# A change to a kernel

A Trainium2 kernel in raw Bass for eight cores. Each change is traced through the code before it is run; then its result is given, and at the end why.

## The inputs

From the reference program:

~~~python
D_MODEL = 2048
BATCH = 1
SEQ = 512
DEPTH = 1
CHUNK = 64
MIX_WIDTH = D_MODEL
HG_HEADS = 8
HG_HEAD_DIM = 128
HG_WIDTH = HG_HEADS * HG_HEAD_DIM
ATT_HEADS = 8
ATT_HEAD_DIM = 128
ATT_WIDTH = ATT_HEADS * ATT_HEAD_DIM
LEFT_CHUNKS = 8
BAND = (LEFT_CHUNKS + 1) * CHUNK
REL_CLIP = 128
D_FF = 5632
CONV_WIDTH = 3
PLE_DIM = 256
EPS = 1e-6
IN_SPLITS = (HG_WIDTH, HG_WIDTH, HG_WIDTH, HG_WIDTH, ATT_WIDTH, ATT_WIDTH, ATT_WIDTH)
IN_COLS = sum(IN_SPLITS)
kernel_name = "hybrid_hgrn2_chunkattn_convffn_ple"
_drawn_inputs = setup_inputs
def setup_inputs(seed: int = 0) -> dict:
    key = jax.random.key(seed)
    ks = jax.random.split(key, 20)
    f32 = jnp.float32
    nrm = lambda k, shape, s: jax.random.normal(k, shape, f32) * s
    return {
        "x": nrm(ks[0], (BATCH, SEQ, D_MODEL), 1.0),
        "p": nrm(ks[1], (DEPTH, BATCH, SEQ, PLE_DIM), 1.0),
        "norm_mix": 1.0 + nrm(ks[2], (DEPTH, D_MODEL), 0.02),
        "w_in": nrm(ks[3], (DEPTH, D_MODEL, IN_COLS), D_MODEL ** -0.5),
        "lb_logits": nrm(ks[4], (DEPTH + 1, HG_WIDTH), 0.5),
        "hg_norm": 1.0 + nrm(ks[5], (DEPTH, HG_HEAD_DIM), 0.02),
        "rel_bias": nrm(ks[6], (DEPTH, ATT_HEADS, 2 * REL_CLIP + 1), 0.5),
        "w_out": nrm(ks[7], (DEPTH, MIX_WIDTH, D_MODEL), MIX_WIDTH ** -0.5),
        "norm_ffn": 1.0 + nrm(ks[8], (DEPTH, D_MODEL), 0.02),
        "w_up": nrm(ks[9], (DEPTH, D_MODEL, 2 * D_FF), D_MODEL ** -0.5),
        "conv_w": nrm(ks[10], (DEPTH, CONV_WIDTH, 2 * D_FF), CONV_WIDTH ** -0.5),
        "conv_b": nrm(ks[11], (DEPTH, 2 * D_FF), 0.02),
        "w_down": nrm(ks[12], (DEPTH, D_FF, D_MODEL), D_FF ** -0.5),
        "norm_ple": 1.0 + nrm(ks[13], (DEPTH, D_MODEL), 0.02),
        "w_ple_gate": nrm(ks[14], (DEPTH, D_MODEL, D_MODEL), D_MODEL ** -0.5),
        "w_ple_proj": nrm(ks[15], (DEPTH, PLE_DIM, D_MODEL), PLE_DIM ** -0.5),
        "final_norm": 1.0 + nrm(ks[16], (D_MODEL,), 0.02),
    }
def setup_inputs(seed=0):
    import zlib
    import numpy as np
    out = dict(_drawn_inputs(seed))
    spreads = {}
    factors = {'norm_mix': 4.549,
     'hg_norm': 5.919,
     'norm_ffn': 12.469,
     'conv_b': 12.382,
     'norm_ple': 200.0,
     'final_norm': 24.528,
     'p': 8.0,
     'w_ple_gate': 8.0,
     'w_ple_proj': 8.0}
    for name, (base, spread) in spreads.items():
        noise = np.random.default_rng([zlib.crc32(name.encode()), seed]).standard_normal(out[name].shape)
        drawn = base * np.exp(spread * noise) if base else spread * noise
        out[name] = __import__('jax').numpy.asarray(drawn.astype(out[name].dtype))
    for name, factor in factors.items():
        out[name] = (out[name] * factor).astype(out[name].dtype)
    return out
~~~

## The kernel

This version passes the check below. Parts that the changes do not touch are left out, as marked.

~~~python
from contextlib import ExitStack
import concourse.bass as bass
from concourse import mybir
F32 = mybir.dt.float32
F32R = mybir.dt.float32r
U32 = mybir.dt.uint32
ALU = mybir.AluOpType
ACT = mybir.ActivationFunctionType
AX = mybir.AxisListType
CORES = 8
P = 128
S = 512
D = 2048
KT = D // P
HEADS = 8
OWN = S // CORES
HALO = 2
T = OWN + HALO
ST = S // P
HIST = S - P
Q0 = P - T
FFT = 5632 // P
# ... lines 23 to 25 left out
LEVELS = 8
GH = 4
# ... lines 28 to 42 stand in the diff
OF = []
_own = [(_kind, _c, _k) for _kind, _c in OWN_PARTS for _k in range(8)]
for (_kind, _h), _follow in zip([(_kind, _h) for _kind in "KF" for _h in range(HEADS)],
                                [(0, 0), (0, 4), (4, 0)] + [(2, 2), (3, 2), (2, 3)] * 2 + [(2, 2), (3, 2), (3, 0)] + [(0, 0)] * 4):
    for _k in range(2):
        OF.append((_kind, _h, _k))
        OF += [_own.pop(0) for _ in range(_follow[_k])]
assert not _own
for _kind, _count, _halves in [
        ("V", 4, 8),
        ("O", DC, KT // 2),
        ("U", 2 * UC, KT // 2),
        ("D", DC, FFT // 2),
        ("G", DC, KT // 2)]:
    for _c in range(_count):
        OF += [(_kind, _c, _k) for _k in range(_halves)]
        if (_kind, _c) == ("D", 0):
            OF += [("E", _e, _k) for _e in range(DC) for _k in range(PK // 2)]
FIRST, LAST = {}, {}
for _n, (_kind, _c, _) in enumerate(OF):
# ... lines 63 to 69 stand in the diff
    while left > 0:
        n += 1
# ... lines 72 to 75 left out
AQ_T = [at for kind, at, _ in OWN_TURNS if kind == "AQ"]
SC_AT, PT_AT = [], []
for _h in range(HEADS):
    SC_AT.append(max([LAST["K", _h] + 2, AQ_T[_h // GH] + 1] + [x + 2 for x in SC_AT[-1:]]))
    PT_AT.append(max([step_after(SC_AT[-1], 3.5)] + [x + 1 for x in PT_AT[-1:]]))
# ... lines 81 to 85 left out
H_SQUARED = [LAST["O", DC - 1] + 4, LAST["D", DC - 1] + 1]
H_TURN = {}
for _r, _kind in enumerate("OD"):
# ... lines 89 to 95 stand in the diff
    return ap.rearrange("p (b two m) -> p b two m", two=2, m=m)[:, :, 1, :]
def build(nc, xT, x_own, gains, w_all, lb_logits, hg_gain, bias_rows, halo_flag, conv, pT, masks, eye,
          gain_rows, outT):
    with ExitStack() as ctx:
        def sem(name):
            return ctx.enter_context(nc.semaphore(name))
        cursor = [(nc.sbuf_base + 63) // 64 * 64]
        def put(name, shape, dt=F32):
            size = 4
            for d in shape[1:]:
                size *= d
# ... lines 107 to 115 stand in the diff
        conv_c = put("conv_c", [P, 2 * FFT, 4])
        ones = put("ones", [P, P])
# ... lines 118 to 134 left out
        window_end, cursor[0] = cursor[0], window_at
        gain_row = put("gain_row", [P, D // 2])
        assert cursor[0] <= window_end
        cursor[0] = window_end
# ... lines 139 to 145 left out
        cursor[0] = score_at
        own_tok = [put(f"own_tok{i}", [P, S]) for i in range(2)]
        cursor[0] = score_at
# ... lines 149 to 154 left out
        cursor[0] = head_at
# ... lines 156 to 160 left out
        cursor[0] = score_at
        tap = [[put(f"tap{half}_{i}", [P, 4, OWN]) for i in range(3)] for half in range(2)]
# ... lines 163 to 167 left out
        assert cursor[0] <= head_end
        post_end = max(cursor[0], score_at + 2 * 4 * UW)
# ... lines 170 to 176 stand in the diff
        bias = put("bias", [P, HEADS, S])
        bias_end = cursor[0]
        cursor[0] = bias_at
# ... lines 180 to 183 left out
        cursor[0] = parts_at = bias_end - 2 * 4 * KT * T
# ... lines 185 to 187 left out
        cursor[0] = parts_at
        n_both = put("n_both", [P, KT, 2 * OWN], F32R)
# ... lines 190 to 196 stand in the diff
        xs_end = cursor[0]
        cursor[0] = xs_at
# ... lines 199 to 202 left out
        gate = put("gate", [P, HEADS, T])
        assert cursor[0] <= xs_end
# ... lines 205 to 218 stand in the diff
        late_row = put("late_row", [P, D // 2])
        assert cursor[0] <= xs_end
        cursor[0] = xs_end
        a_at = cursor[0]
        a_hi = put("a_hi", [P, KT, S], F32R)
        a_lo = put("a_lo", [P, KT, S], F32R)
# ... lines 225 to 232 stand in the diff
        unit_in = [sem(f"unit_in{i}") for i in range(RING + MORE + EARLY)]
        first_in = [sem(f"first_in{i}") for i in range(4)]
# ... lines 235 to 238 left out
        h_in = sem("h_in")
        row_in = sem("row_in")
# ... lines 241 to 245 left out
        ms_done = sem("ms_done")
        root_ready = sem("root_ready")
# ... lines 248 to 254 stand in the diff
        own_turned = sem("own_turned")
        own_ready = sem("own_ready")
# ... lines 257 to 283 left out
        y_att = sem("y_att")
        yh_ready = sem("yh_ready")
        yl_ready = sem("yl_ready")
        h_ready = sem("h_ready")
# ... lines 288 to 294 left out
        n_high = sem("n_high")
        n_ready = sem("n_ready")
# ... lines 297 to 302 stand in the diff
        f_ready = sem("f_ready")
        fh_ready = sem("fh_ready")
# ... lines 305 to 310 left out
        row_moved = sem("row_moved")
        row_applied = sem("row_applied")
# ... lines 313 to 315 left out
        slot_of, load_of, before = [], [], []
        last_in = {}
        for u in range(HALVES // 2):
            later = u - MIXER // 2
            if later < 0:
                i = u % RING
            elif later < EARLY:
                i = RING + MORE + later
            else:
                i = NEXT[(later - EARLY) % (RING + MORE)]
            before.append(last_in.get(i))
            load_of.append(1 if i not in last_in else load_of[last_in[i]] + 1)
            slot_of.append(i)
            last_in[i] = u
        def landed(n):
            if n < 4:
                return first_in[n], 16
            if n >= HALVES - 2:
                return last_in_half[n - HALVES + 2], 16
            return unit_in[slot_of[n // 2]], 16 * (load_of[n // 2] - (slot_of[n // 2] < 2))
# ... lines 336 to 341 stand in the diff
        @block.sync
        def _(sp):
            def load_x(i):
                sp.dma_start(xs[:, 2 * i:2 * i + 2, :], xT[:, 2 * i:2 * i + 2, :]).then_inc(x_in[i], 16)
            def load_half(n):
                sp.dma_start(raw(n), w_all[n // 2][:, n % 2 * HW:n % 2 * HW + HW]).then_inc(landed(n)[0], 16)
# ... lines 348 to 353 left out
                load_x(i)
            load_half(2)
# ... lines 356 to 364 stand in the diff
                    sp.wait_ge(half_done, FIRST["V", 3] + 2 * ((slot_of[u] - RING) // 2) + 2)
                if u == HALVES // 2 - 1:
                    load_half(2 * u)
                    load_half(2 * u + 1)
                else:
                    sp.dma_start(ring[slot_of[u]][:], w_all[u]).then_inc(unit_in[slot_of[u]], 16)
            for i in range(DC):
                cols = slice(S * i, S * i + S)
                sp.wait_ge(*((res_act, i + 1) if i < 2 else (res_dve, i - 1)))
                sp.dma_start(outT[:, cols], h[0:OWN, cols]).then_inc(stored, 16)
            sp.wait_ge(stored, 16 * DC)
        @block.gpsimd
        def _(pool):
# ... lines 378 to 380 left out
            for i, m in enumerate(POOL_SQ):
                pool.wait_ge(x_in[m // 2], 16)
                pool.wait_ge(sq_added[0], i + 1)
                nc.gpsimd.tensor_tensor(sq[0][:], xs[:, m, :], xs[:, m, :], ALU.mult).then_inc(sq_ready[0], 1)
                pool.wait_ge(sq_ready[0], i + 1)
                nc.gpsimd.tensor_tensor(sq_sum[0][:], sq_sum[0][:], sq[0][:], ALU.add).then_inc(sq_added[0], 1)
# ... lines 387 to 397 stand in the diff
                    pool.wait_ge(conv_ready, j + 1)
                    pool.wait_ge(silu_done, c + 1)
                    if c:
                        pool.wait_ge(fl_ready, c)
                    nc.gpsimd.tensor_tensor(f_tmp[:], silu[:], t2, ALU.mult).then_inc(f_ready, 1)
# ... lines 403 to 435 stand in the diff
                    act.wait_ge(sq_added[1], i)
                nc.scalar.activation(sq[1 + i % 2][:], xs[:, m, :], ACT.Square).then_inc(sq_ready[1], 1)
            def copy_own(i, kind, c):
                act.wait_ge(half_done, LAST[kind, c] + 1)
# ... lines 440 to 443 left out
                nc.scalar.activation(own_tok[i % 2][0:T, :], bank[2 + i % 2][0:T, :], ACT.Copy,
                                     scale=tok_rstd[0:T, ST:ST + 1]).then_inc(own_copied, 1)
            def take_own(i, kind, c):
                act.wait_ge(own_turned, i + 1)
                src = bank[6 + i % 2][:, 0:GH * T].rearrange("p (h t) -> p h t", t=T)
                if kind == "AQ":
                    inst = nc.scalar.activation(aq[:, GH * c:GH * c + GH, :], src, ACT.Copy)
                elif kind == "RQ":
                    act.wait_ge(q_zeroed, 1)
                    inst = nc.scalar.activation(qg[c][:].rearrange("p (h t) -> p h t", t=P)[:, :, Q0:P], src, ACT.Silu)
                else:
                    inst = nc.scalar.activation(gate[:, GH * c:GH * c + GH, :], src, ACT.Silu)
                inst.then_inc(own_ready, 1)
# ... lines 457 to 461 left out
            def copy_prob(hd):
                act.wait_ge(pt_done, hd + 1)
                nc.scalar.activation(prob_t[:, hd, :, :].rearrange("p j t -> p (j t)"), bank[5][:, 0:ST * T],
                                     ACT.Copy).then_inc(pt_copied, 1)
            def sigmoids(hd):
# ... lines 467 to 470 left out
                nc.scalar.activation(k_sig[:], f_pre[:], ACT.Sigmoid, scale=-1.0).then_inc(f_sigs, 1)
            def copy_values(c):
                if c:
                    act.wait_ge(mix_done, c)
                for j in (0, 2):
                    act.wait_ge(iv_done, (ST - 1) * c + j + 1)
                    nc.scalar.activation(iv[:, j, :], bank[j][:], ACT.Copy,
                                         scale=tok_rstd[:, j:j + 1]).then_inc(iv_act, 1)
            def copy_hist(g):
                act.wait_ge(hist_done, g + 1)
                for i in range(2):
                    nc.scalar.activation(
                        inter[:, GH * g + 2 * i:GH * g + 2 * i + 2, :, :].rearrange("p h j t -> p (h j t)"),
                        bank[4 + i][:, 0:2 * (ST - 1) * T], ACT.Copy).then_inc(hist_copied, 1)
# ... lines 485 to 487 left out
            def root_o(g):
                act.wait_ge(hg_ms, g + 1)
                nc.scalar.activation(o_rs[:, 0:GH * T], bank[7][:, 0:GH * T], ACT.Sqrt, bias=eps[:],
                                     scale=1.0 / P).then_inc(hg_root, 1)
            def copy_att(c):
# ... lines 493 to 496 left out
                nc.scalar.activation(dst[:, :, OWN:T], src[:, :, 0:HALO], ACT.Copy).then_inc(y_att, 1)
            def y_high(i):
                act.wait_ge(*((y_ready, i + 1) if i < 2 else (y_att, i - 1)))
                nc.scalar.activation(y_hi[:, GH * i:GH * i + GH, :], y[:, GH * i:GH * i + GH, :],
                                     ACT.Copy).then_inc(yh_ready, 1)
            def square_h(r, c, tokens):
                act.wait_ge(h_ready, DC * r + c + 1)
                nc.scalar.activation(h_sq[0:tokens, :], h[0:tokens, S * c:S * c + S], ACT.Square,
                                     accum_out=ssq[0:tokens, r, c:c + 1]).then_inc(h_squared, 1)
            def root_h(r, tokens):
                act.wait_ge(h_summed, r + 1)
                nc.scalar.activation(h_root[0:tokens, r:r + 1], ss[0:tokens, r:r + 1], ACT.Sqrt, bias=eps[0:tokens, :],
                                     scale=1.0 / D).then_inc(root_ready, 1)
            def stream_high(r, c):
                act.wait_ge(nf_ready, DC * r + c + 1)
                tiles = slice(4 * c, 4 * c + 4)
                dst = n_both[:, tiles, 0:OWN] if r else n_hi[:, tiles, :]
                nc.scalar.activation(dst, n_f[:, tiles, 0:OWN if r else T], ACT.Copy).then_inc(n_high, 1)
            def copy_u(j):
                act.wait_ge(half_done, LAST["U", j] + 1)
                if j >= 2:
                    act.wait_ge(u_turned, j - 1)
                if j == 0:
# ... lines 520 to 525 stand in the diff
                    act.wait_ge(f_ready, c)
                nc.scalar.activation(silu[:], tap[0][2][:], ACT.Silu).then_inc(silu_done, 1)
            def f_high(c):
                act.wait_ge(f_ready, c + 1)
                nc.scalar.activation(f_both[:, 4 * c:4 * c + 4, 0:OWN], f_tmp[:], ACT.Copy).then_inc(fh_ready, 1)
            def upper_gate(c):
                act.wait_ge(half_done, LAST["G", c] + 1)
                if c >= 2:
                    act.wait_ge(h_ready, 2 * DC + c - 1)
                nc.scalar.activation(g_sig[c % 2][0:OWN, :], bank[4 + c][OWN:2 * OWN, :], ACT.Copy).then_inc(gu_ready, 1)
            def sigmoid_gate(c):
# ... lines 537 to 542 left out
                else:
                    act.wait_ge(half_done, HALVES)
                    act.wait_ge(h_ready, 2 * DC + c - 1)
                    src = bank[4 + c][0:OWN, :]
                nc.scalar.activation(sig, src, ACT.Sigmoid, scale=h_rstd[0:OWN, 1:2]).then_inc(gs_ready, 1)
# ... lines 548 to 551 left out
            for m in range(KT):
                if m % 2 == 0:
                    act.wait_ge(x_in[m // 2], 16)
                nc.scalar.activation(a_hi[:, m, :], xs[:, m, :], ACT.Copy,
                                     scale=gain[:, 0, m:m + 1]).then_inc(nh_ready, 1)
# ... lines 557 to 572 left out
            act.dma_start(bias[0:T], bias_rows).then_inc(const_in, 16)
            act.dma_start(conv_c[:], conv).then_inc(const_in, 16)
# ... lines 575 to 578 left out
            nc.scalar.activation(root[:], bank[7][:], ACT.Sqrt, bias=eps[:], scale=1.0 / D)
            nc.scalar.activation(tok_root[:, 0:ST], bank[6][:, 0:2 * ST].rearrange("p (j two) -> p j two", two=2)[:, :, 0],
                                 ACT.Sqrt, bias=eps[:], scale=1.0 / D)
            nc.scalar.activation(tok_root[0:T, ST:ST + 1], bank[6][0:T, 2 * ST:2 * ST + 1],
                                 ACT.Sqrt, bias=eps[0:T, :], scale=1.0 / D).then_inc(root_ready, 1)
            for n in range(1, HALVES + 5):
# ... lines 585 to 590 left out
                for c in range(DC - 1):
                    if n == LAST["G", c] + 1:
# ... lines 593 to 599 stand in the diff
                    nc.scalar.activation(lb[:, 1:3, :], lb[:, 1:3, :], ACT.Exp).then_inc(lb_exp, 1)
                for i, (kind, at, c) in enumerate(OWN_TURNS):
                    if n == at + 1:
# ... lines 603 to 610 left out
                for g in range(2):
# ... lines 612 to 616 left out
                        root_o(g)
                    if n == REC_AT[g] + 3:
# ... lines 619 to 628 stand in the diff
                    act.dma_start(gain_row[:], gain_rows).then_inc(row_in, 16)
                for c in range(DC):
                    if n == LAST["O", c] + 1:
                        square_h(0, c, T)
                    if n == LAST["D", c] + 1:
                        square_h(1, c, OWN)
                for r in range(2):
                    if n == H_SQUARED[r] + 2:
                        root_h(r, (T, OWN)[r])
# ... lines 638 to 646 stand in the diff
                for c in range(DC):
                    if n == LAST["G", c] + (3 if c < DC - 1 else 1):
                        sigmoid_gate(c)
                    if n == LAST["G", c] + (7 if c < DC - 1 else 4):
# ... lines 651 to 654 left out
            for c in range(2):
                cols = slice(S * c, S * c + S)
                act.wait_ge(h_factored, 3)
                act.wait_ge(row_applied, c + 1)
                nc.scalar.activation(h[0:OWN, cols], out_row[c][0:OWN, :], ACT.Copy,
                                     scale=h_rstd[0:OWN, 2:3]).then_inc(res_act, 1)
        @block.vector
        def _(dve):
            steps = [0]
            def step(inst):
                steps[0] += 1
                inst.then_inc(dve_steps, 1)
            def settle():
# ... lines 668 to 675 stand in the diff
                nc.vector.scalar_tensor_tensor(a_lo[:, m, :], xs[:, m, :], gain[:, 0, m:m + 1],
                                               a_hi[:, m, :].bitcast(F32), ALU.mult, ALU.subtract).then_inc(nl_ready, 1)
            def lower_bounds():
                dve.wait_ge(const_in, 8 * 16)
                nc.vector.tensor_copy(halo_first[0:T, 0:HALO], ident[0:T, OWN:T])
                nc.vector.tensor_copy(halo_first[0:T, HALO:T], ident[0:T, 0:OWN]).then_inc(order_ready, 1)
                step(nc.vector.tensor_tensor(lb[:, 0, :], lbl[:, 0, :], lbl[:, 1, :], ALU.max))
                settle()
                nc.vector.tensor_tensor(lb[:, 1, :], lbl[:, 0, :], lb[:, 0, :], ALU.subtract)
                nc.vector.tensor_tensor(lb[:, 2, :], lbl[:, 1, :], lb[:, 0, :], ALU.subtract).then_inc(lb_step, 1)
                dve.wait_ge(lb_exp, 1)
                step(nc.vector.tensor_tensor(lb[:, 3, :], lb[:, 1, :], lb[:, 2, :], ALU.add))
# ... lines 688 to 690 left out
                step(nc.vector.tensor_tensor(lb[:, 4, :], lb[:, 1, :], lb[:, 3, :], ALU.mult))
# ... lines 692 to 694 left out
            def evac_tile(t, dst):
                dve.wait_ge(half_done, (LAST["K", t] if t < HEADS else LAST["F", t - HEADS]) + 1)
                if t > HEADS:
                    dve.wait_ge(f_prep, t - HEADS)
                nc.vector.tensor_tensor(dst[:], bank[t % 2][:], rstd[:], ALU.mult).then_inc(tile_read, 1)
# ... lines 700 to 703 left out
            def softmax(hd):
# ... lines 705 to 708 left out
                nc.vector.scalar_tensor_tensor(prob[b][0:T, :], bank[4][0:T, :], float(P) ** -0.5, bias[0:T, hd, :],
                                               ALU.mult, ALU.add).then_inc(sc_read, 1)
# ... lines 711 to 716 left out
                nc.vector.tensor_scalar(prob[b][0:T, :], prob[b][0:T, :], row_inv[0:T, b:b + 1], None,
                                        ALU.mult).then_inc(sc_prob, 1)
# ... lines 719 to 723 left out
            def decays(hd):
                g, at = hd // GH, hd % GH * P
# ... lines 726 to 735 left out
                nc.vector.scalar_tensor_tensor(k_hist[g][:, hd % GH, 1:HIST], k_sig[:, 1:HIST], rest,
                                               f_pre[:, 0:HIST - 1], ALU.mult, ALU.mult).then_inc(f_prep, 1)
            def halves(buf, m):
                return buf[:, 0:S].rearrange("p (b two m) -> p b two m", two=2, m=m)
            def level(g, lvl):
                q, k, f = qg[g], kg[g], fg[g]
                dve.wait_ge(lvl_done, LEVELS * g + lvl + 1)
                if lvl == 0:
                    dve.wait_ge(f_prep, GH * g + GH)
                    dve.wait_ge(own_ready, RQ_AT + g + 1)
                    nc.vector.tensor_tensor(q[:], q[:], f[:, 0:S], ALU.mult).then_inc(lvl_ready, 1)
# ... lines 747 to 760 left out
                nc.vector.tensor_tensor(f[:, nxt:nxt + nb // 2], f_m[:, :, 0], f_m[:, :, 1], ALU.mult).then_inc(lvl_ready, 1)
# ... lines 762 to 768 left out
            def copy_values(c):
                if c:
                    dve.wait_ge(mix_done, c)
                for j in (1, 3):
                    dve.wait_ge(*((iv_done, (ST - 1) * c + j + 1) if j < ST - 1 else (half_done, LAST["V", c] + 1)))
                    nc.vector.tensor_scalar(iv[:, j, :], bank[j][:], tok_rstd[:, j:j + 1], None,
                                            ALU.mult).then_inc(iv_dve, 1)
            def gate_o(g):
                dve.wait_ge(mix_done, g + 1)
                nc.vector.scalar_tensor_tensor(
                    o_gate[:, 0:GH * T], bank[6][:, 0:GH * T], hgn[:, 0:1],
                    gate[:, GH * g:GH * g + GH, :].rearrange("p h t -> p (h t)"), ALU.mult, ALU.mult).then_inc(hg_og, 1)
            def norm_o(g):
# ... lines 782 to 788 left out
                nc.vector.tensor_tensor(dst[:, :, OWN:T], src[:, :, 0:HALO], rs[:, :, 0:HALO], ALU.mult).then_inc(y_ready, 1)
            def y_low(i):
                dve.wait_ge(yh_ready, i + 1)
                cols = slice(GH * i, GH * i + GH)
                nc.vector.tensor_tensor(y_lo[:, cols, :], y[:, cols, :], y_hi[:, cols, :].bitcast(F32),
                                        ALU.subtract).then_inc(yl_ready, 1)
            def add_out(c):
                if c == 0:
                    dve.wait_ge(h_in, 16)
                dve.wait_ge(half_done, LAST["O", c] + 1)
                cols = h[0:T, S * c:S * c + S]
                nc.vector.tensor_tensor(cols, cols, bank[c][0:T, :], ALU.add).then_inc(h_ready, 1)
            def add_down(c):
                dve.wait_ge(half_done, LAST["D", c] + 1)
                cols = h[0:OWN, S * c:S * c + S]
                step(nc.vector.tensor_tensor(cols, cols, bank[4 + c][0:OWN, :], ALU.add))
                settle()
                nc.vector.tensor_tensor(cols, cols, bank[4 + c][OWN:2 * OWN, :], ALU.add).then_inc(h_ready, 1)
            def sum_h(r):
# ... lines 808 to 813 left out
                nc.vector.tensor_reduce(ss[0:tokens, r:r + 1], src, AX.X, ALU.add).then_inc(h_summed, 1)
            def factor_h(r):
                tokens = OWN if r else T
                dve.wait_ge(root_ready, r + 2)
                inst = nc.vector.reciprocal(h_rstd[0:tokens, r:r + 1], h_root[0:tokens, r:r + 1])
                if r == 0:
                    step(inst)
                    settle()
                    inst = nc.vector.tensor_tensor(h_rstd[0:T, 0:1], h_rstd[0:T, 0:1], flag[0:T, :], ALU.mult)
                inst.then_inc(h_factored, 1)
            def stream_gain(r, c):
# ... lines 825 to 829 left out
                if r == 0:
                    nc.vector.tensor_tensor(dst[:, :, 0:HALO], src[:, :, OWN:T], g.to_broadcast([P, 4, HALO]), ALU.mult)
                    nc.vector.tensor_tensor(dst[:, :, HALO:T], src[:, :, 0:OWN], g.to_broadcast([P, 4, OWN]),
                                            ALU.mult).then_inc(nf_ready, 1)
                else:
                    nc.vector.tensor_tensor(dst[:, :, 0:OWN], src, g.to_broadcast([P, 4, OWN]), ALU.mult).then_inc(nf_ready, 1)
            def stream_low(r, c):
                dve.wait_ge(n_high, DC * r + c + 1)
                tiles = slice(4 * c, 4 * c + 4)
                hi, lo = (n_both[:, tiles, 0:OWN], n_both[:, tiles, OWN:]) if r else (n_hi[:, tiles, :], n_lo[:, tiles, :])
                nc.vector.tensor_tensor(lo, n_f[:, tiles, 0:OWN if r else T], hi.bitcast(F32), ALU.subtract).then_inc(n_ready, 1)
            def taps(j):
                c, half = divmod(j, 2)
                dve.wait_ge(u_turned, j + 1)
# ... lines 844 to 850 stand in the diff
            def sum_gate(c):
                dve.wait_ge(gu_ready, c + 1)
                sig = g_sig[c % 2][0:OWN, :]
                nc.vector.tensor_tensor(sig, sig, bank[4 + c][0:OWN, :], ALU.add).then_inc(gate_summed, 1)
            def apply_gate(c):
                dve.wait_ge(gs_ready, c + 1)
                dve.wait_ge(half_done, LAST["E", c] + 1)
                sig = g_sig[c % 2][0:OWN, :]
                step(nc.vector.tensor_tensor(sig, sig, bank[c][0:OWN, :], ALU.mult))
                settle()
                cols = h[0:OWN, S * c:S * c + S]
                nc.vector.tensor_tensor(cols, cols, sig, ALU.add).then_inc(h_ready, 1)
            nc.vector.memset(sq_sum[1][:], 0.0).then_inc(sq_added[1], 1)
            def add_square(i):
                dve.wait_ge(sq_ready[1], i + 1)
                dve.wait_ge(sq_added[1], i + 1)
                nc.vector.tensor_tensor(sq_sum[1][:], sq_sum[1][:], sq[1 + i % 2][:], ALU.add).then_inc(sq_added[1], 1)
# ... lines 868 to 880 left out
            nc.vector.tensor_tensor(sq_sum[1][:], sq_sum[1][:], sq_sum[0][:], ALU.add).then_inc(sq_added[1], 1)
# ... lines 882 to 890 left out
            for n in range(1, HALVES + 5):
# ... lines 892 to 894 left out
                for c in range(DC):
                    if n == LAST["O", c] + 1:
                        add_out(c)
                    if n == LAST["D", c] + 1:
# ... lines 899 to 905 left out
                    stream_gain(*H_TURN[n - 1])
                if n - 3 in H_TURN:
# ... lines 908 to 914 stand in the diff
                for g in range(2):
                    if LEVEL_AT[g] < n <= LEVEL_AT[g] + LEVELS:
# ... lines 917 to 933 left out
                for r in range(2):
                    if n == H_SQUARED[r] + 1:
                        sum_h(r)
# ... lines 937 to 943 stand in the diff
                    nc.vector.tensor_tensor(p_lo[:], p_own[:], p_hi[:].bitcast(F32), ALU.subtract).then_inc(pl_ready, 1)
                for c in range(DC):
                    if n == LAST["G", c] + 1 and c < DC - 1:
                        sum_gate(c)
                    if n == LAST["G", c] + (5 if c < DC - 1 else 3):
# ... lines 949 to 952 left out
            cols = slice(2 * S, 3 * S)
            dve.wait_ge(row_moved, 1)
            dve.wait_ge(row_applied, 3)
            nc.vector.tensor_scalar(h[0:OWN, cols], out_row[2][0:OWN, :], h_rstd[0:OWN, 2:3], None,
                                    ALU.mult).then_inc(res_dve, 1)
            cols = slice(3 * S, 4 * S)
            nc.vector.scalar_tensor_tensor(h[0:OWN, cols], h[0:OWN, cols], h_rstd[0:OWN, 2:3], row_gain(DC - 1),
                                           ALU.mult, ALU.mult).then_inc(res_dve, 1)
        @block.tensor
# ... lines 962 to 968 stand in the diff
                if k == 0 and t >= 2:
                    pe.wait_ge(tile_read, t - 1)
# ... lines 971 to 998 left out
            def own_columns(n, k, out, x_hi, x_lo, t0, t1, tiles, ready=None):
                for kk in range(2):
# ... lines 1001 to 1004 left out
                    nc.tensor.matmul(out, x_hi[:, kt, t0:t1], hi, start=kt == 0, stop=False)
                    nc.tensor.matmul(out, x_lo[:, kt, t0:t1], hi, start=False, stop=False)
                    mm = nc.tensor.matmul(out, x_hi[:, kt, t0:t1], lo, start=False, stop=kt == tiles - 1)
# ... lines 1008 to 1019 left out
                return mm
# ... lines 1021 to 1028 stand in the diff
                    mm = window_values(n, i, k)
                elif kind in ("AQ", "RQ", "OG"):
# ... lines 1031 to 1038 left out
                elif kind == "U":
                    if k == 0:
                        pe.wait_ge(*((u_copied, i - 1) if i >= 2 else (h_ready, i + 1)))
                    mm = own_columns(n, k, bank[i % 2][0:T, :], n_hi, n_lo, 0, T, KT, (n_ready, 0) if i == 0 else None)
                elif kind == "D":
                    mm = paired_columns(n, k, bank[4 + i], f_both, FFT, (fl_ready, 0) if i == 0 else None)
                elif kind == "E":
# ... lines 1046 to 1051 stand in the diff
                        mm = paired_columns(n, k, bank[4 + i], n_both, KT, (n_ready, DC) if i == 0 else None)
                    else:
                        mm = own_columns(n, k, bank[4 + i][0:OWN, :], n_both[:, :, 0:OWN], n_both[:, :, OWN:], 0, OWN, KT)
                mm.then_inc(half_done, 1)
            def window_norm():
                pe.wait_ge(sq_added[1], len(ACT_SQ) + 2)
                nc.tensor.matmul(bank[7][:], ones[:], sq_sum[1][:], start=True, stop=True)
                for j in range(ST + 1):
                    cols = slice(j * P, (j + 1) * P) if j < ST else slice(S - T, S)
                    mm = nc.tensor.matmul(bank[6][0:cols.stop - cols.start, 2 * j:2 * j + 2], sq_sum[1][:, cols],
# ... lines 1062 to 1085 left out
            def level(g, lvl):
# ... lines 1087 to 1096 left out
                for c in range(GH):
                    cols = slice(c * P, (c + 1) * P)
# ... lines 1099 to 1105 left out
            def history(g):
# ... lines 1107 to 1112 left out
                for i in range(GH):
                    for j in range(ST - 1):
                        at = (i % 2 * (ST - 1) + j) * T
# ... lines 1116 to 1147 left out
            def turn_h(r, c):
                tokens = (T, OWN)[r]
                pe.wait_ge(h_ready, DC * r + c + 1)
                if r == 0 and c == 0:
                    pe.wait_ge(y_att, 2)
# ... lines 1153 to 1157 left out
            def sort_tokens():
                pe.wait_ge(h_squared, DC)
                pe.wait_ge(order_ready, 1)
                nc.tensor.matmul(bank[4][0:T, S - DC:S], halo_first[0:T, :], ssq[0:T, 0, :], start=True,
                                 stop=True).then_inc(h_sorted, 1)
# ... lines 1163 to 1168 stand in the diff
                mm.then_inc(u_turned, 1)
            for n in range(HALVES):
# ... lines 1171 to 1177 left out
                for i, (_, at, _) in enumerate(OWN_TURNS):
                    if n == at:
# ... lines 1180 to 1199 left out
def kernel(x, p, norm_mix, w_in, lb_logits, hg_norm, rel_bias, w_out, norm_ffn,
# ... lines 1201 to 1209 left out
    WIDTH = HEADS * P
    def tiles(part, hd):
        at = part * WIDTH + hd * P
# ... lines 1213 to 1254 left out
    for core in range(CORES):
# ... lines 1256 to 1278 left out
~~~

## The check

Each version is built for the chip and then run in the instruction-level simulator with its race detector on. The run must end, and the outputs must be finite and agree with the reference within bounds. A version can fail by a data race, a semaphore race, a deadlock, NaN or inf, wrong values, a read of memory that it has not written, or a refusal by the build. The simulator fills memory that was never written with NaN and refuses most reads of bytes that still belong to an earlier tile.

## Change 1, to the kernel above

~~~diff
--- before.py
+++ after.py
@@ -28,15 +28,15 @@
 POOL_SQ = list(range(0, KT, 2))
 ACT_SQ = list(range(1, KT, 2))
 SQ_AFTER = [5, 12]
-RING = 4
+RING = 5
 QUARTERS = 8
 MORE = QUARTERS + 1
-NEXT = [12, 0, 1, 4, 5, 2, 6, 7, 3, 8, 9, 10, 11]
+NEXT = [13, 1, 2, 5, 6, 3, 7, 8, 4, 9, 10, 0, 11, 12]
 EARLY = 3
 UW = 2048
 HW = UW // 2
-NSPLIT = 4
-AHEAD = NSPLIT - 1
+NHIGH = 6
+AHEAD = NHIGH - 1
 DC = D // S
 UC = FFT // 4
 OWN_PARTS = [("AQ", 0), ("AQ", 1), ("OG", 0), ("OG", 1), ("RQ", 0), ("RQ", 1)]
@@ -63,7 +63,6 @@
     FIRST.setdefault((_kind, _c), _n)
     LAST[_kind, _c] = _n
 HALVES = len(OF)
-SHARED = FIRST["E", 0]
 MIXER = FIRST["O", 0]
 def step_after(n, us):
     left = us
@@ -89,7 +88,6 @@
     for _c in range(DC):
         H_TURN[LAST[_kind, _c] + (3 if _c < DC - 1 else 2)] = (_r, _c)
 assert LEVEL_AT[0] + LEVELS <= LEVEL_AT[1] and LEVEL_AT[1] + LEVELS <= REC_AT[0]
-LOW_DVE = 3 * HW // 4
 def level_offset(m):
     return 1024 - 1024 // m
 def odd_blocks(ap, m):
@@ -107,9 +105,19 @@
             off = cursor[0]
             cursor[0] += (size + 31) // 32 * 32
             return nc.alloc_sbuf_tensor_at(name, shape, dt, offset=off)
-        ring = [put(f"ring{i}", [P, UW]) for i in range(RING)]
-        w_hi = [put(f"w_hi{i}", [P, HW], F32R) for i in range(NSPLIT)]
-        w_lo = [put(f"w_lo{i}", [P, HW], F32R) for i in range(NSPLIT)]
+        ring, low_ring = [], []
+        def put_unit(name):
+            at = cursor[0]
+            raw_unit = put(name, [P, UW])
+            cursor[0] = at
+            return raw_unit, put(f"{name}_lo", [P, UW], F32R)
+        def add_unit(name):
+            raw_unit, low_unit = put_unit(name)
+            ring.append(raw_unit)
+            low_ring.append(low_unit)
+        for i in range(RING):
+            add_unit(f"ring{i}")
+        w_hi = [put(f"w_hi{i}", [P, HW], F32R) for i in range(NHIGH)]
         tok_root = put("tok_root", [P, ST + 1])
         tok_rstd = put("tok_rstd", [P, ST + 1])
         gain = put("gain", [P, 4, KT])
@@ -170,7 +178,7 @@
         cursor[0] = score_at
         n_f = put("n_f", [P, KT, T])
         cursor[0] = score_at
-        early = [put(f"early{i}", [P, UW]) for i in range(2)]
+        early = [put_unit(f"early{i}") for i in range(2)]
         assert cursor[0] <= head_end
         cursor[0] = head_end
         bias_at = cursor[0]
@@ -190,7 +198,7 @@
         assert cursor[0] <= bias_end
         cursor[0] = parts_at - 4 * UW
         assert cursor[0] >= post_end
-        middle = put("middle", [P, UW])
+        middle = put_unit("middle")
         cursor[0] = bias_end
         xs_at = cursor[0]
         xs = put("xs", [P, KT, S])
@@ -205,14 +213,14 @@
         cursor[0] = late_at
         aq = put("aq", [P, HEADS, T])
         cursor[0] = xs_at
-        early.insert(0, put("early2", [P, UW]))
+        early.insert(0, put_unit("early2"))
         cursor[0] = xs_at
-        h = put("h", [P, D])
         out_row_at = cursor[0]
         f_both = put("f_both", [P, FFT, 2 * OWN], F32R)
         f_tmp = put("f_tmp", [P, 4, OWN])
         p_hi = put("p_hi", [P, PK, OWN], F32R)
         p_lo = put("p_lo", [P, PK, OWN], F32R)
+        h = put("h", [P, D])
         assert cursor[0] <= xs_end
         cursor[0] = out_row_at
         out_row = [put(f"out_row{c}", [P, S]) for c in range(DC - 1)]
@@ -225,8 +233,10 @@
         a_end = cursor[0]
         for i in range(QUARTERS):
             cursor[0] = a_at + i % 2 * (a_end - a_at) // 2 + i // 2 * 4 * UW
-            ring.append(put(f"ring{RING + i}", [P, UW]))
-        ring += [middle] + early
+            add_unit(f"ring{RING + i}")
+        for raw_unit, low_unit in [middle] + early:
+            ring.append(raw_unit)
+            low_ring.append(low_unit)
         cursor[0] = a_end
         assert cursor[0] <= nc.sbuf_usable_end, (cursor[0], nc.sbuf_usable_end)
         bank = [ctx.enter_context(nc.psum_tensor(f"bank{i}", [P, S], F32)) for i in range(8)]
@@ -248,7 +258,6 @@
         rstd_ready = sem("rstd_ready")
         hi_ready = sem("hi_ready")
         lo_ready = sem("lo_ready")
-        lo_pool = sem("lo_pool")
         half_done = sem("half_done")
         tile_read = sem("tile_read")
         own_copied = sem("own_copied")
@@ -297,6 +306,7 @@
         u_copied = sem("u_copied")
         u_turned = sem("u_turned")
         taps_ready = sem("taps_ready")
+        last_tap = sem("last_tap")
         pool_steps = sem("pool_steps")
         conv_ready = sem("conv_ready")
         silu_done = sem("silu_done")
@@ -336,6 +346,9 @@
         def raw(n):
             at = n % 2 * HW
             return ring[slot_of[n // 2]][:, at:at + HW]
+        def low_part(n):
+            at = n % 2 * HW
+            return low_ring[slot_of[n // 2]][:, at:at + HW]
         def row_gain(c):
             return (gain_row, late_row)[c // 2][0:OWN, c % 2 * S:c % 2 * S + S]
         block = ctx.enter_context(nc.Block())
@@ -356,9 +369,7 @@
             load_half(3)
             for u in range(2, HALVES // 2):
                 if before[u] is not None:
-                    sp.wait_ge(lo_ready, 2 * before[u] + 2)
-                    if 2 * before[u] >= SHARED:
-                        sp.wait_ge(lo_pool, 2 * before[u] + 2 - SHARED)
+                    sp.wait_ge(half_done, 2 * before[u] + 2)
                 elif slot_of[u] >= RING + QUARTERS:
                     sp.wait_ge(y_ready, 2)
                 elif u >= RING:
@@ -387,11 +398,9 @@
             for j in range(2 * UC):
                 c, half = divmod(j, 2)
                 t0, t1, t2 = (tap[half][i][:] for i in range(3))
-                at = 4 * j
                 pool.wait_ge(taps_ready, j + 1)
-                nc.gpsimd.tensor_tensor(t1, t1, t0, ALU.add)
-                nc.gpsimd.tensor_tensor(t2, t2, conv_c[:, at:at + 4, 3:4].to_broadcast([P, 4, OWN]),
-                                        ALU.add).then_inc(pool_steps, 1)
+                nc.gpsimd.tensor_tensor(t1, t1, t0, ALU.add).then_inc(pool_steps, 1)
+                pool.wait_ge(last_tap, j + 1)
                 pool.wait_ge(pool_steps, j + 1)
                 nc.gpsimd.tensor_tensor(t2, t2, t1, ALU.add).then_inc(conv_ready, 1)
                 if half:
@@ -403,33 +412,23 @@
                     pool.wait_ge(fh_ready, c + 1)
                     nc.gpsimd.tensor_tensor(f_both[:, 4 * c:4 * c + 4, OWN:], f_tmp[:],
                                             f_both[:, 4 * c:4 * c + 4, 0:OWN].bitcast(F32), ALU.subtract).then_inc(fl_ready, 1)
-            for n in range(SHARED, HALVES + 4):
-                if n == FIRST["G", 1]:
-                    pool.wait_ge(row_in, 16)
-                    pool.wait_ge(half_done, LAST["D", DC - 1] + 1)
-                    pool.wait_ge(lo_pool, n - SHARED)
-                    nc.gpsimd.tensor_copy(late_row[0:OWN, :], gain_row[OWN:2 * OWN, :]).then_inc(row_moved, 1)
+            pool.wait_ge(row_in, 16)
+            pool.wait_ge(half_done, LAST["D", DC - 1] + 1)
+            nc.gpsimd.tensor_copy(late_row[0:OWN, :], gain_row[OWN:2 * OWN, :]).then_inc(row_moved, 1)
+            for c in range(DC - 1):
+                cols = slice(S * c, S * c + S)
+                if c == DC - 2:
                     pool.wait_ge(row_moved, 1)
-                for c in range(DC - 1):
-                    if n == LAST["G", c] + 12:
-                        cols = slice(S * c, S * c + S)
-                        pool.wait_ge(row_in, 16)
-                        if c == DC - 2:
-                            pool.wait_ge(row_moved, 1)
-                        pool.wait_ge(h_ready, 2 * DC + c + 1)
-                        nc.gpsimd.tensor_tensor(out_row[c][0:OWN, :], h[0:OWN, cols], row_gain(c),
-                                                ALU.mult).then_inc(row_applied, 1)
-                if n < HALVES:
-                    pool.wait_ge(hi_ready, n + 1)
-                    nc.gpsimd.tensor_tensor(w_lo[n % NSPLIT][:, LOW_DVE:], raw(n)[:, LOW_DVE:],
-                                            w_hi[n % NSPLIT][:, LOW_DVE:].bitcast(F32), ALU.subtract).then_inc(lo_pool, 1)
+                pool.wait_ge(h_ready, 2 * DC + c + 1)
+                nc.gpsimd.tensor_tensor(out_row[c][0:OWN, :], h[0:OWN, cols], row_gain(c),
+                                        ALU.mult).then_inc(row_applied, 1)
         @block.scalar
         def _(act):
             def high(n):
                 act.wait_ge(*landed(n))
-                if n >= NSPLIT:
-                    act.wait_ge(half_done, n - NSPLIT + 1)
-                nc.scalar.activation(w_hi[n % NSPLIT][:], raw(n), ACT.Copy).then_inc(hi_ready, 1)
+                if n >= NHIGH:
+                    act.wait_ge(half_done, n - NHIGH + 1)
+                nc.scalar.activation(w_hi[n % NHIGH][:], raw(n), ACT.Copy).then_inc(hi_ready, 1)
             def square(m):
                 i = ACT_SQ.index(m)
                 if i >= 2:
@@ -520,6 +519,16 @@
                     act.wait_ge(h_factored, 1)
                 nc.scalar.activation(u_tok[j % 2][0:T, :], bank[j % 2][0:T, :], ACT.Copy,
                                      scale=h_rstd[0:T, 0:1]).then_inc(u_copied, 1)
+            def tap_last(j):
+                c, half = divmod(j, 2)
+                act.wait_ge(u_turned, j + 1)
+                if c:
+                    act.wait_ge(*((silu_done, c) if half == 0 else (f_ready, c)))
+                for k in range(4):
+                    at = 4 * j + k
+                    inst = nc.scalar.activation(tap[half][2][:, k, :], bank[2 + half][:, k * T + HALO:(k + 1) * T],
+                                                ACT.Identity, bias=conv_c[:, at, 3:4], scale=conv_c[:, at, 2:3])
+                inst.then_inc(last_tap, 1)
             def silu_gate(c):
                 act.wait_ge(conv_ready, 2 * c + 1)
                 if c:
@@ -593,7 +602,7 @@
                         upper_gate(c)
                 if n - 2 in H_TURN:
                     stream_high(*H_TURN[n - 2])
-                if 3 < n < HALVES - AHEAD:
+                if 6 < n + AHEAD < HALVES and n > 1:
                     high(n + AHEAD)
                 if n == LB_AT:
                     act.wait_ge(lb_step, 1)
@@ -619,10 +628,10 @@
                         y_high(g)
                     if n == ATT_AT[g] + 1:
                         copy_att(g)
+                        if g:
+                            act.wait_ge(y_att, 2)
+                            act.dma_start(h[0:T, :], x_own).then_inc(h_in, 16)
                         y_high(2 + g)
-                if n == MIXER:
-                    act.wait_ge(lo_ready, MIXER + 2)
-                    act.dma_start(h[0:T, :], x_own).then_inc(h_in, 16)
                 if n == FIRST["V", 2]:
                     act.wait_ge(tile_read, 2 * HEADS)
                     act.wait_ge(lvl_masked, 2 * LEVELS)
@@ -638,9 +647,11 @@
                 for j in range(2 * UC):
                     if n == LAST["U", j] + 1:
                         copy_u(j)
-                    if j % 2 == 0 and n == LAST["U", j] + 6:
+                    if n == LAST["U", j] + 5:
+                        tap_last(j)
+                    if j % 2 == 0 and n == LAST["U", j] + 10:
                         silu_gate(j // 2)
-                    if j % 2 == 1 and n == LAST["U", j] + 7:
+                    if j % 2 == 1 and n == LAST["U", j] + 11:
                         f_high(j // 2)
                 if n == LAST["O", 1]:
                     nc.scalar.activation(p_hi[:], p_own[:], ACT.Copy).then_inc(ph_ready, 1)
@@ -668,8 +679,7 @@
                 dve.wait_ge(dve_steps, steps[0])
             def low(n):
                 dve.wait_ge(hi_ready, n + 1)
-                cols = slice(0, LOW_DVE if n >= SHARED else HW)
-                nc.vector.tensor_tensor(w_lo[n % NSPLIT][:, cols], raw(n)[:, cols], w_hi[n % NSPLIT][:, cols].bitcast(F32),
+                nc.vector.tensor_tensor(low_part(n), raw(n), w_hi[n % NHIGH][:].bitcast(F32),
                                         ALU.subtract).then_inc(lo_ready, 1)
             def window_low(m):
                 dve.wait_ge(nh_ready, m + 1)
@@ -844,7 +854,7 @@
                 if c:
                     dve.wait_ge(*((silu_done, c) if half == 0 else (f_ready, c)))
                 u = bank[2 + half][:, 0:4 * T].rearrange("p (m t) -> p m t", t=T)
-                for i in range(3):
+                for i in range(2):
                     inst = nc.vector.tensor_tensor(tap[half][i][:], u[:, :, i:i + OWN],
                                                    conv_c[:, 4 * j:4 * j + 4, i:i + 1].to_broadcast([P, 4, OWN]), ALU.mult)
                 inst.then_inc(taps_ready, 1)
@@ -908,7 +918,7 @@
                     stream_low(*H_TURN[n - 3])
                 if n == LAST["D", DC - 1] + 1:
                     low(n + AHEAD - 1)
-                if 3 < n < HALVES - AHEAD and n != LAST["D", DC - 1]:
+                if 6 < n + AHEAD < HALVES and n > 1 and n != LAST["D", DC - 1]:
                     low(n + AHEAD)
                 if n == LB_AT:
                     lower_bounds()
@@ -937,7 +947,7 @@
                     if n == H_SQUARED[r] + 3:
                         factor_h(r)
                 for j in range(2 * UC):
-                    if n == LAST["U", j] + 4:
+                    if n == LAST["U", j] + 5:
                         taps(j)
                 if n == LAST["O", 1]:
                     dve.wait_ge(ph_ready, 1)
@@ -962,7 +972,7 @@
         def _(pe):
             def parts(n, kk, width):
                 cols = slice(kk * width, (kk + 1) * width)
-                return w_hi[n % NSPLIT][:, cols], w_lo[n % NSPLIT][:, cols]
+                return w_hi[n % NHIGH][:, cols], low_part(n)[:, cols]
             def window_tile(n, kind, i, k):
                 t = i + (HEADS if kind == "F" else 0)
                 out = bank[t % 2][:]
@@ -1021,8 +1031,6 @@
             def half_unit(n):
                 kind, i, k = OF[n]
                 pe.wait_ge(lo_ready, n + 1)
-                if n >= SHARED:
-                    pe.wait_ge(lo_pool, n - SHARED + 1)
                 if kind in "KF":
                     mm = window_tile(n, kind, i, k)
                 elif kind == "V":
@@ -1046,6 +1054,8 @@
                     if i == 0:
                         pe.wait_ge(pl_ready, 1)
                     pe.wait_ge(*((u_copied, 2 * UC - 1 + i) if i < 2 else (taps_ready, 2 * UC - 3 + i)))
+                    if i >= 2:
+                        pe.wait_ge(last_tap, 2 * UC - 3 + i)
                     mm = own_columns(n, k, bank[i][0:OWN, :], p_hi, p_lo, 0, OWN, PK)
                 else:
                     if i < DC - 1:
@@ -1163,6 +1173,8 @@
             def turn_u(j):
                 pe.wait_ge(u_copied, j + 1)
                 pe.wait_ge(*((taps_ready, j - 1) if j >= 2 else (h_ready, 2 + j + 1)))
+                if j >= 2:
+                    pe.wait_ge(last_tap, j - 1)
                 for k in range(4):
                     mm = nc.tensor.transpose(bank[2 + j % 2][:, k * T:(k + 1) * T], u_tok[j % 2][0:T, k * P:(k + 1) * P],
                                              ident[0:T, 0:T])
~~~

### Trace

1. Hunks in order.
- Constants: RING 5, a 14-entry NEXT, NHIGH 6, AHEAD 5. SHARED, LOW_DVE and lo_pool go.
- Allocation: each unit gets an F32 and an F32R name at one address. w_lo goes, w_hi has 6 buffers.
- xs overlay: h moves behind p_lo, so f_both starts at xs_at.
- SP: reload waits for `half_done`.
- Pool: bias add and low-split loop go, row work moves after the conv loop.
- ACT: new `tap_last`, new semaphore last_tap, x_own DMA moves to ATT_AT[1]+1, silu at +10, f_high at +11.
- DVE: `low` writes in place, `taps` does two products at +5.
- PE: low_part, waits on last_tap before reusing banks 2 and 3.

2. Space. Before: ring 4×8192 plus eight 4096-byte split buffers, 65536 bytes. After: 5×8192 plus 6×4096, 65536. The xs overlay is 22528 + 1024 + 512 + 512 + 8192 = 32768 bytes, exactly xs (16×512×4). `assert cursor[0] <= xs_end` holds.

3. Slots. NEXT lists 0 to 13 once each. Slots 0-4 are ring, 5-12 quarters, 13 middle, 14-16 early. MIXER is 32+48+32 = 112. Units 51 to 55 hold slots 1, 2, 3, 4, 0. Units 56-58 use the early slots, 59 uses 13, 60 uses 1 (waits half_done 104), 61 uses 2 (106), 62 and 63 use 5 and 6 (106), 64 uses 3 (108). `before[u]` is always an earlier unit, so SP alone closes no cycle.

4. In-place split. `high(n)` reads raw after `landed(n)`, and `low` waits `hi_ready, n + 1` and overwrites the same bytes elementwise. PE waits `lo_ready, n + 1`. Could a reload overwrite low parts? `sp.wait_ge(half_done, 2 * before[u] + 2)` covers both halves. For w_hi, high(6) waits half_done 1 and high(n+5) waits half_done n, the same lag as before. The F32R operand is written under an F32R name.

5. Prologue and tail. The loop starts at n=2 with half 7, where the old loop started at n=4 with half 7; halves 0-6 belong to left-out lines. At n = LAST["D",3] DVE skips one low, and the next iteration issues `low(n + AHEAD - 1)` and then `low(n + AHEAD)`. The last is HALVES-1. Does the longer lookahead block ACT on early2, which waits y_ready 2? ACT asks for half 112 at n=107; the REC_AT values are left out, so no cycle can be shown.

6. Early buffers now hold live low parts longer. n_f over early0 and early1 is first written after turn_h(0,0), which needs h_ready 1, hence half_done 120, past early1's last half 117. f_both over early2 is written after f_ready, which follows U and so all of O.

7. h DMA. It waits `y_att, 2`; y_high(1) supplies y_ready 2 if issued before y_high(3). Other tenants of the last 8 KiB of xs stand in left-out lines, so nothing is claimed about them. early2 no longer overlaps h, which accounts for the removed lo_ready wait.

8. tap_last arithmetic. Operand `bank[2 + half][:, k * T + HALO:(k + 1) * T]` is 64 columns, equal to the old i=2 slice. Scale is `conv_c[:, at, 2:3]` and bias `conv_c[:, at, 3:4]`, both [128,1] pointers, legal for ScalarE. Pool forms t1+t0, waits last_tap, then adds into t2, so the bias enters once. Pool's self-read of t1 is held by `pool_steps, j + 1`.

9. Reuse of taps and banks. For c>0, tap_last waits silu_done c or f_ready c, so the old t2 is consumed. turn_u(j) waits taps_ready j-1 and last_tap j-1 before writing bank 2+j%2 again. E waits both before banks 2 and 3: for i=2, 2*UC-1 = 21, which is j=20. PE writes are ordered against both readers.

10. The readers against each other. For j=0, DVE `taps(0)` waits `u_turned, 1` and reads `u = bank[2 + half][:, 0:4 * T]`. ACT `tap_last(0)` waits the same `u_turned, 1` and reads bank 2 on the same 128 partitions. Both stand at `n == LAST["U", j] + 5`. Does either wait for the other? taps waits u_turned and, for c>0, silu_done or f_ready; tap_last has the same list. taps_ready is consumed by Pool and PE, last_tap by Pool and PE. No edge runs between the two engines here.

11. Middle trip j=11: both wait u_turned 12 and f_ready 5, then read bank 3. Last trip j=21: u_turned 22, f_ready 10, bank 3. The pattern holds on all 22 trips. Each side has several instructions, two DVE products of 256 elements and four ACT passes of 64, released by the same PE increment, so overlap is natural.

12. Is a pair of reads harmless? The Trainium skill's PSUM page says two engines on one bank and 32-partition quadrant at once raise PSUM_COLLISION, "reads against reads included", with mostly wrong data for colliding readers. Different columns do not help. The old code had only DVE reading these banks here. Elsewhere the printed code keeps the engines apart: copy_values gives ACT banks 0 and 2 and DVE banks 1 and 3, and sum_gate waits gu_ready.

13. Pool tail. The late_row copy and out_row overlay f_both at xs_at to xs_at+10240; `half_done, LAST["D", DC - 1] + 1` orders them after D's reads. out_row[2] waits row_moved and every out_row waits h_ready. No wait on lo_pool survives in printed lines.

14. Deadlock through ACT. With c as the pair and U's first half as 0, tap_last(2c) is at 16c+12, silu at 16c+17, tap_last(2c+1) at 16c+20, f_high at 16c+26. Each needs only earlier issues. D half 20 needs f_high(10), issued at LAST U+11, before it.

15. Weighing. The in-place split, slot rotation and overlay hold in printed lines; the h DMA rests partly on unseen tenants. The fault found is the unordered ACT and DVE access to banks 2 and 3 from the first U column on. The remaining doubt is whether the check counts two reads as a bank conflict. The forecast is a PSUM bank conflict, first at j=0.

Verdict before the run: it fails with a data race (chance of passing: 45 in 100).

### Result

The version failed with a data race.

~~~text
PsumBankConflict: PSUM bank conflict (core 0): DVE READ(bank2) and the earlier Activation READ(bank2) both use PSUM bank 2, partitions 0-31, and nothing orders them: the earlier instruction is Activation instruction #285 and engine DVE is only synchronized with Activation instructions through #281.
Prior Instruction I-1574 : ACT Activation out=[dt.float32@tap0_2_110_set+192:[[256, 128], [1, 64]]] in=[dt.float32@bank2_set+200:[[512, 128], [1, 64]], dt.float32@conv_c_68_set+15:[[352, 128], [1, 1]], dt.float32@conv_c_68_set+14:[[352, 128], [1, 1]], 0] func=ActivationFunctionType.Identity  update:S[last_tap]++1
Current Instruction I-3501 : DVE TensorTensor wait:S[u_turned]>=1 out=[dt.float32@tap0_0_108_set:[[256, 128], [1, 256]]] in=[dt.float32@bank2_set:[[512, 128], [66, 4], [1, 64]], dt.float32@conv_c_68_set:[[352, 128], [4, 4], [0, 64]]] op=AluOpType.mult 
~~~

## Trying a fix

Step 10 found this fault: I-1574 is a `tap_last(0)` pass and I-3501 is the first product of `taps(0)`, both reading bank 2. A repair must order the readers on every trip; `tap_last` can wait for `taps_ready`, which follows both DVE products.

~~~diff
--- before.py
+++ after.py
@@ -523,4 +523,5 @@
                 c, half = divmod(j, 2)
                 act.wait_ge(u_turned, j + 1)
+                act.wait_ge(taps_ready, j + 1)
                 if c:
                     act.wait_ge(*((silu_done, c) if half == 0 else (f_ready, c)))
~~~

ACT reads only after DVE's second product, and PE still waits for both readers before refilling a bank. The new risk is a cycle, but in that turn ACT issues `high(n + AHEAD)` before `tap_last`, so DVE's `low` is supplied and `taps` is reached. Later increments of `taps_ready` follow the counted ones. Overlays and slot turns used only after the first U column have not yet been shown clean, which is the remaining doubt. Chance of passing: 86 in 100.

The patched version passed the check.

The pass confirms, in the simulator, that the added wait orders the two readers and closes no cycle; the patched version was not run on a chip. It cures the fault. It gives up the overlap of the `tap_last` passes with the two products of `taps` on the same bank, and keeps the rest of the change. The pass covers the hunks together, so none is proven alone. The printed code shows no further place to mend.

## Why change 1 failed

The deciding rule is the Trainium skill's, on its PSUM page: two engines must not access one bank and quadrant at the same time, even if both only read. Before change 1 all three products sat on DVE, so one engine read banks 2 and 3 there.

A chip would be harmed whenever the reads overlap: the page reports the collision error on 20 of 20 executes for ScalarE and VectorE reads made to overlap. Overlap in this kernel is likely, not run.

The trace in hindsight. Steps 10 and 12 decided the case, and both hold: one found no edge between the readers, the other brought the rule on reads. The recounts hold: 65536 bytes before and after, 32768 for the xs overlay, slots 1, 2, 3, 4, 0 for units 51 to 55, half_done 120 for the first h_ready, and 10240 bytes for late_row with out_row.

The result settles step 15's doubt: the checker does count two reads. The patched version's pass settles, for the simulator, what step 5 left open over `REC_AT` and step 7 over unseen tenants of xs, since the patch leaves those lines alone. Both steps rested on left-out lines. Step 7 is loose in one word: `y_high(1)` does not raise `y_ready` but waits for its count of 2, which `norm_o` on DVE raises; if `y_high(1)` is issued first, ACT carries that wait to the DMA. Step 6 is wrong in one detail: `n_f` takes 16×66×4 = 4224 bytes from `score_at`, so it lies over `early0` alone and not over `early1`; the order that the step finds holds all the same. Step 11's overlap in time remains likely, not run.

To carry over. When part of the work on a PSUM tile moves from one engine to another, check that a semaphore orders the two engines' accesses to each bank and quadrant, even if both only read; a shared wait on the producer does not order them.
